# A change to a kernel

A Trainium2 kernel in raw Bass. Each change is traced through the code before it is run; then its result is given, and at the end why.

## The inputs

From the reference program:

~~~python
D_MODEL = 1024
BATCH = 1
SEQ = 256
DEPTH = 1
N_META = 16
EPS = 1e-6
MLA_HEADS = 8
Q_LORA = 384
KV_LORA = 256
QK_NOPE = 64
QK_ROPE = 32
V_DIM = 64
ROPE_BASE = 10000.0
Q_BLOCK = 128
LRU_WIDTH = D_MODEL
LRU_BLOCKS = 8
LRU_BW = LRU_WIDTH // LRU_BLOCKS
CONV_WIDTH = 4
LRU_C = 8.0
N_EXPERTS = 32
TOP_K = 4
D_FF = D_MODEL
SWIGLU_ALPHA = 1.702
SWIGLU_LIMIT = 7.0
EXPERT_BLOCK = 128
OFF_CQ = 0
OFF_CKV = OFF_CQ + Q_LORA
OFF_KR = OFF_CKV + KV_LORA
OFF_RX = OFF_KR + QK_ROPE
OFF_RG = OFF_RX + LRU_WIDTH
OFF_GATE = OFF_RG + LRU_WIDTH
D_IN = OFF_GATE + 2 * D_MODEL
kernel_name = 'hybrid_mla_rglru_moe_meta'
_drawn_inputs = setup_inputs
def setup_inputs(seed: int = 0) -> dict:
    key = jax.random.key(seed)
    ks = jax.random.split(key, 32)
    f32 = jnp.float32
    def nrm(k, shape, scale):
        return jax.random.normal(k, shape, f32) * scale
    def gain(k, shape):
        return 1.0 + 0.01 * jax.random.normal(k, shape, f32)
    L = DEPTH
    a0 = jax.random.uniform(ks[13], (L, LRU_WIDTH), f32, 0.9, 0.999)
    return {
        'x': nrm(ks[0], (BATCH, SEQ, D_MODEL), 1.0),
        'meta_tokens': nrm(ks[1], (N_META, D_MODEL), 1.0),
        'norm_mix_g': gain(ks[2], (L, D_MODEL)),
        'w_in': nrm(ks[3], (L, D_MODEL, D_IN), D_MODEL ** -0.5),
        'b_gate': nrm(ks[4], (L, 2 * D_MODEL), 0.02),
        'q_norm_g': gain(ks[5], (L, Q_LORA)),
        'w_uq': nrm(ks[6], (L, Q_LORA, MLA_HEADS * (QK_NOPE + QK_ROPE)), Q_LORA ** -0.5),
        'kv_norm_g': gain(ks[7], (L, KV_LORA)),
        'w_ukv': nrm(ks[8], (L, KV_LORA, MLA_HEADS * (QK_NOPE + V_DIM)), KV_LORA ** -0.5),
        'w_ao': nrm(ks[9], (L, MLA_HEADS * V_DIM, D_MODEL), (MLA_HEADS * V_DIM) ** -0.5),
        'conv_w': nrm(ks[10], (L, CONV_WIDTH, LRU_WIDTH), CONV_WIDTH ** -0.5),
        'conv_b': nrm(ks[11], (L, LRU_WIDTH), 0.02),
        'w_rg_a': nrm(ks[12], (L, LRU_BLOCKS, LRU_BW, LRU_BW), LRU_BW ** -0.5),
        'b_rg_a': nrm(ks[14], (L, LRU_WIDTH), 0.02),
        'w_rg_x': nrm(ks[15], (L, LRU_BLOCKS, LRU_BW, LRU_BW), LRU_BW ** -0.5),
        'b_rg_x': nrm(ks[16], (L, LRU_WIDTH), 0.02),
        'rg_lambda': jnp.log(a0) - jnp.log1p(-a0),
        'w_ro': nrm(ks[17], (L, LRU_WIDTH, D_MODEL), LRU_WIDTH ** -0.5),
        'w_out': nrm(ks[18], (L, D_MODEL, D_MODEL), D_MODEL ** -0.5),
        'norm_ffn_g': gain(ks[19], (L, D_MODEL)),
        'w_router': nrm(ks[20], (L, D_MODEL, N_EXPERTS), D_MODEL ** -0.5),
        'b_router': nrm(ks[21], (L, N_EXPERTS), 0.01),
        'w_up': nrm(ks[22], (L, N_EXPERTS, D_MODEL, 2 * D_FF), D_MODEL ** -0.5),
        'b_up': nrm(ks[23], (L, N_EXPERTS, 2 * D_FF), 0.02),
        'w_down': nrm(ks[24], (L, N_EXPERTS, D_FF, D_MODEL), D_FF ** -0.5),
        'b_down': nrm(ks[25], (L, N_EXPERTS, D_MODEL), 0.02),
        'norm_final_g': gain(ks[26], (D_MODEL,)),
    }
def setup_inputs(seed=0):
    import zlib
    import numpy as np
    out = dict(_drawn_inputs(seed))
    spreads = {}
    factors = {'b_gate': 3.245,
     'q_norm_g': 4.503,
     'kv_norm_g': 3.686,
     'b_rg_a': 33.802,
     'b_rg_x': 13.977,
     'b_up': 5.218,
     'b_down': 20.99,
     'norm_final_g': 176.431,
     'conv_b': 3.084,
     'norm_ffn_g': 3.097,
     'b_router': 4.33}
    for name, (base, spread) in spreads.items():
        noise = np.random.default_rng([zlib.crc32(name.encode()), seed]).standard_normal(out[name].shape)
        drawn = base * np.exp(spread * noise) if base else spread * noise
        out[name] = __import__('jax').numpy.asarray(drawn.astype(out[name].dtype))
    for name, factor in factors.items():
        out[name] = (out[name] * factor).astype(out[name].dtype)
    return out
~~~

## The kernel

This version passes the check below. Parts that the changes do not touch are left out, as marked.

~~~python
import math
from contextlib import ExitStack
import numpy as np
import concourse.bass as bass
from concourse import mybir
F32 = mybir.dt.float32
I32 = mybir.dt.int32
ALU = mybir.AluOpType
ACT = mybir.ActivationFunctionType
AX_X = mybir.AxisListType.X
P = 128
D = 1024
N_META = 16
SEQ = 256
T = SEQ + N_META
EPS = 1e-6
HEADS = 8
Q_LORA, KV_LORA = 384, 256
NOPE, ROPE, VD = 64, 32, 64
# ... lines 20 to 23 left out
E = 32
# ... lines 25 to 29 left out
OFF_KR = OFF_CKV + KV_LORA
OFF_RX = OFF_KR + ROPE
OFF_RG = OFF_RX + D
OFF_GATE = OFF_RG + D
KT = D // P
QT = Q_LORA // P
KVT = KV_LORA // P
TT = SEQ // P
# ... lines 38 to 43 left out
BLOCKS = SEQ // CAP
UNROLL = 4
GROUPS = E // UNROLL
PER_EXPERT = 12
NCOL = E * BLOCKS + UNROLL
# ... lines 49 to 55 left out
NVEC = _n
CA = {}
# ... lines 58 to 61 left out
NCA = _n
# ... lines 63 to 68 left out
def constants():
# ... lines 70 to 87 left out
    n = np.arange(NCOL)
    b[:E, slice(*CB["pick"])] = (n[None, :] % E == np.arange(E)[:, None])
# ... lines 90 to 103 stand in the diff
M0 = len(LOADS)
def layer(nc, x_in, meta_in, vec_in, ca_in, cb_in, w_in, w_uq, w_ukv, w_ao, w_rg_a, w_rg_x, w_ro, w_out,
          norm_ffn_g, w_router, b_router, w_up, b_up, w_down, b_down, norm_final_g, out):
    with ExitStack() as ctx:
        def sb(name, shape, dt=F32):
            return ctx.enter_context(nc.sbuf_tensor(name, shape, dt))
        def sem(name):
            return ctx.enter_context(nc.semaphore(name))
        ring = sb("ring", [P, SLOTS, SLOT])
        X = sb("X", [P, TT, D])
        ca = sb("ca", [P, NCA])
# ... lines 115 to 117 left out
        work = sb("work", [P, WORK])
        ps = ctx.enter_context(nc.psum_tensor("ps", [P, 8, 512], F32))
        at = [0]
        def view(n, start=None):
            a = at[0] if start is None else start
            if start is None:
                at[0] += n
            assert a + n <= WORK, (a, n)
            return work[:, a:a + n]
# ... lines 127 to 129 left out
        vtok = view(3 * 512).rearrange("p (k n) -> p k n", k=3)
        cq_at = at[0]
        cq = view(QT * SEQ).rearrange("p (k t) -> p k t", k=QT)
        ckv_at = at[0]
        ckv = view(KVT * T).rearrange("p (k t) -> p k t", k=KVT)
        oT = view(4 * SEQ).rearrange("p (k t) -> p k t", k=4)
        rg_at = at[0]
# ... lines 137 to 140 left out
        av = view(2 * T).rearrange("p (k t) -> p k t", k=2)
# ... lines 142 to 147 stand in the diff
        xs = view(3 * D, rg_at).rearrange("p (k d) -> p k d", k=3)
        metab = view(D, rg_at + 3 * D)
        sqq = view(QT * SEQ, rg_at + 4 * D - 768).rearrange("p (k t) -> p k t", k=QT)
        sqk = view(KVT * T, cq_at + 1312).rearrange("p (k t) -> p k t", k=KVT)
# ... lines 152 to 171 stand in the diff
        gpickT = view(2 * TT * P).rearrange("p (b i t) -> p b i t", b=2, i=TT)
# ... lines 173 to 176 left out
        sg = view(512)
# ... lines 178 to 190 stand in the diff
        ident = ca[:, slice(*CA["ident"])]
        ones = ca[:, slice(*CA["ones"])]
        maskc = ca[:, slice(*CA["mask"])]
# ... lines 194 to 213 left out
        hbg = col(16)
        sp = col(32)
        ssx = col(3)
        rsx = col(3)
# ... lines 218 to 226 left out
        esum = col(2)
# ... lines 228 to 235 stand in the diff
        vecT_done, vec_ready, softplus_in, sp_exp = sem("vecT_done"), sem("vec_ready"), sem("softplus_in"), sem("sp_exp")
        x_sumsq, x_var, x_std, xs_ready = sem("x_sumsq"), sem("x_var"), sem("x_std"), sem("xs_ready")
        proj_done, proj_read = sem("proj_done"), sem("proj_read")
        lora_sq, lora_sum, lora_var, lora_std, lora_ready = (sem(n) for n in
                                                             ("lora_sq", "lora_sum", "lora_var", "lora_std", "lora_ready"))
        krot_done, qrot_done, rope_ready, rope_read = (sem(n) for n in
                                                       ("krot_done", "qrot_done", "rope_ready", "rope_read"))
        scores_done, rowmax_ready, exp_done, probs_ready = (sem(n) for n in
                                                            ("scores_done", "rowmax_ready", "exp_done", "probs_ready"))
        scores_read, probsT_done, probsT_ready, attn_done, attn_ready = (sem(n) for n in
            ("scores_read", "probsT_done", "probsT_ready", "attn_done", "attn_ready"))
        conv_ready, gelu_arg, gelu_tanh, lru_arg, lru_sqrt, gelu_free, y_ready_s, gates_used = (sem(n) for n in
            ("conv_ready", "gelu_arg", "gelu_tanh", "lru_arg", "lru_sqrt", "gelu_free", "y_ready_s", "gates_used"))
        branch_done, branch_read, h_ready = (sem(n) for n in
                                                       ("branch_done", "branch_read", "h_ready"))
        h_sumsq, h_var, h_std, xn2_ready, xn2T_done, xn2T_ready = (sem(n) for n in
            ("h_sumsq", "h_var", "h_std", "xn2_ready", "xn2T_done", "xn2T_ready"))
        logits_done, gexp_done, mask_ready, pos_done, gate_ready, gateT_done, gateT_ready, bdn_done = (
            sem(n) for n in ("logits_done", "gexp_done", "mask_ready", "pos_done", "gate_ready",
                             "gateT_done", "gateT_ready", "bdn_done"))
        flag_ready = sem("flag_ready")
        route_ready, gather_done, xe_ready, xeT_done, xeT_ready = (sem(n) for n in
            ("route_ready", "gather_done", "xe_ready", "xeT_done", "xeT_ready"))
        gpickT_done, gpickT_ready, hidden_read, glu_ready, sig_done, act_ready = (sem(n) for n in
            ("gpickT_done", "gpickT_ready", "hidden_read", "glu_ready", "sig_done", "act_ready"))
        actT_done, actT_ready, y_ready, scat_done, scat_added = (sem(n) for n in
# ... lines 262 to 291 stand in the diff
            return [(t, min(P, nk(b) - P * t)) for t in range(3) if nk(b) > P * t]
        @block.sync
        def _(spe):
# ... lines 295 to 301 stand in the diff
            for n, (kind, a, w) in enumerate(LOADS):
                s = n % SLOTS
                if n >= SLOTS:
                    spe.wait_ge(weights_used, n - SLOTS + 1)
# ... lines 306 to 325 left out
            def expert_loads(it, i):
                for u in range(UNROLL):
                    for c in range(PER_EXPERT):
# ... lines 329 to 331 left out
                        if c < KT:
                            src = w_up[0, i * UNROLL + u, P * c:P * c + P, :]
                            dst = ring[:, s, :]
                        else:
                            r = 2 * P * (c - KT)
                            src = w_down[0, i * UNROLL + u, r:r + 2 * P, :].rearrange("(k p) n -> p k n", p=P)
# ... lines 338 to 347 left out
            for i in range(TT):
                spe.wait_ge(fin_ready, i + 1)
                spe.dma_start(out[0, P * i:P * i + P, :], X[:, i, :]).then_inc(out_stored, 16)
# ... lines 351 to 366 stand in the diff
            def settle(ins):
                if owed[0]:
                    ins.then_inc(weights_used, owed[0])
                    owed[0] = 0
            def slot_of(n):
                return n % SLOTS
            def wait_load(n):
                s = slot_of(n)
                total = sum(32 if LOADS[m][0] == "gates" else 16 for m in range(s, n + 1, SLOTS))
                pe.wait_ge(slot_loaded[s], total)
            def wslot(n, k):
                return ring[:, slot_of(n), :].rearrange("p (k n) -> p k n", k=k)
            load_at = {}
            for n, (kind, a, w) in enumerate(LOADS):
# ... lines 381 to 389 stand in the diff
                        return n, c - a, LOADS[n][2]
            def project(job, c, width, lo, hi, part=0, last=False):
                n, o, w = in_cols(c)
                wait_load(n)
                b = begin(job)
                wv = ring[:, slot_of(n), 0:KT * w].rearrange("p (k n) -> p k n", k=KT)
                for k in range(KT):
                    ins = nc.tensor.matmul(ps[part:part + width, b, 0:hi - lo], wv[:, k, o:o + width],
                                           xnT[:, k, lo:hi], start=(k == 0), stop=(k == KT - 1))
                    if k == 0:
                        settle(ins)
                ins.then_inc(proj_done, 1)
                if last:
                    owed[0] += 1
# ... lines 404 to 425 left out
            for k in range(KVT):
                ins = nc.tensor.matmul(ps[:, 5, 0:T], ones, sqk[:, k, :], start=(k == 0), stop=(k == KVT - 1))
# ... lines 428 to 433 stand in the diff
                wait_load(n)
                b = begin(("q", h))
                wv = ring[:, slot_of(n), 0:QT * 384].rearrange("p (k n) -> p k n", k=QT)
# ... lines 437 to 447 left out
            wv = wslot(n, KVT)
# ... lines 449 to 456 left out
            for t in range(3):
                b = begin(("v", t))
                m = min(P, T - P * t)
                for k in range(KVT):
                    ins = nc.tensor.matmul(ps[0:m, b, :].rearrange("p (h d) -> p h d", h=HEADS),
                                           ckv[:, k, P * t:P * t + m],
                                           wv[:, k, :].rearrange("p (h d) -> p h d", h=HEADS)[:, :, NOPE:P],
# ... lines 464 to 471 stand in the diff
            for g in range(4):
                nc.tensor.matmul(ps[NOPE:QD, 4 + g, :].rearrange("p (h t) -> p h t", h=2), rotm,
                                 qh[NOPE:QD, 2 * g:2 * g + 2, :], start=True, stop=True).then_inc(qrot_done, 1)
            def attention_step(s):
                if s < NU:
                    h, b = UNITS[s]
                    if s == 0:
                        pe.wait_ge(rope_ready, 5)
                        pe.wait_ge(proj_read, JOB[("v", 2)] + 1)
                    if s >= 2:
# ... lines 482 to 496 stand in the diff
                    pe.wait_ge(probsT_ready, r + 1)
                    if r >= 1:
                        pe.wait_ge(attn_ready, r)
# ... lines 500 to 508 stand in the diff
                wv = ring[:, slot_of(n), 0:4 * P].rearrange("p (g k n) -> p g k n", g=2, k=2)
                for g, name in ((0, "ra"), (1, "ri")):
# ... lines 511 to 521 left out
            for p in range(1, 4):
                for name, off, lo in (("rx", OFF_RX, 0), ("rg", OFF_RG, N_META)):
                    for k in range(2):
                        i = 2 * p + k
                        project((name, i), off + P * i, P, lo, T, last=(k == 1))
                        if (name, i) in step_after:
                            attention_step(step_after[(name, i)])
                lru_gates(p)
            n_out = [0]
# ... lines 531 to 558 stand in the diff
                if p == 0:
                    pe.wait_ge(y_ready_s, 4)
                for i in range(2):
                    b = branch_begin()
                    for k in range(KT):
                        ins = nc.tensor.matmul(ps[:, b, 0:SEQ], wv[:, k, P * i:P * i + P], gel[:, k, :],
                                               start=(k == 0), stop=(k == KT - 1))
                        if k == 0:
# ... lines 567 to 594 stand in the diff
                ins = nc.tensor.matmul(ps[:, i, 0:E], ones[0:1, :], brt[0:1, :], start=False, stop=True)
# ... lines 596 to 601 left out
            nc.tensor.matmul(ps[:, 3, 0:E], ones, selm[:, 1, :], start=False, stop=True).then_inc(pos_done, 1)
# ... lines 603 to 699 left out
            for i in range(TT):
# ... lines 701 to 705 left out
                ins.then_inc(last_scat, 1)
        @block.scalar
        def _(act):
            chain = [0]
            def link(ins):
# ... lines 711 to 719 stand in the diff
                                 accum_out=ssx[0:N_META, 2:3]).then_inc(x_sumsq, 1)
            act.wait_ge(x_var, 1)
            nc.scalar.activation(rsx, ssx, ACT.Sqrt).then_inc(x_std, 1)
            act.wait_ge(softplus_in, 1)
            nc.scalar.activation(sp[:, 0:8], sp[:, 0:8], ACT.Exp, scale=-1.0).then_inc(sp_exp, 1)
            act.wait_ge(vec_ready, 1)
# ... lines 726 to 732 stand in the diff
                elif kind == "cq":
                    ins = nc.scalar.activation(cq[:, i, :], ps[:, b, 0:SEQ], ACT.Copy)
# ... lines 735 to 751 left out
                elif kind == "rg":
                    if i >= 2:
                        act.wait_ge(gelu_free, i // 2)
                    ins = nc.scalar.activation(xg[:, i % 2, :], ps[:, b, 0:SEQ], ACT.Copy)
                elif kind == "ra":
                    if i >= 2:
                        act.wait_ge(y_ready_s, i // 2)
# ... lines 759 to 773 stand in the diff
                    return
                b = UNITS[s][1]
                act.wait_ge(rowmax_ready, s + 1)
                nc.scalar.activation(S[:, s % 2, 0:nk(b)], S[:, s % 2, 0:nk(b)], ACT.Exp, bias=nmx[:, s % 2:s % 2 + 1],
                                     accum_out=sm[:, s % 2:s % 2 + 1]).then_inc(exp_done, 1)
            def gelu(p):
                act.wait_ge(gelu_arg, p + 1)
                nc.scalar.activation(ug, ug, ACT.Tanh, scale=GELU_C).then_inc(gelu_tanh, 1)
            def decay(p):
# ... lines 783 to 785 left out
                for k in range(2):
                    i = 2 * p + k
                    nc.scalar.activation(av[:, k, :], tr[:, k, :], ACT.Exp, bias=hc[:, i:i + 1], scale=hc[:, i:i + 1])
                    ins = nc.scalar.activation(th[:, k, :], tr[:, k, :], ACT.Tanh, bias=nhc[:, i:i + 1],
                                               scale=nhc[:, i:i + 1])
                ins.then_inc(lru_tanh, 1)
                act.wait_ge(lru_arg, p + 1)
                nc.scalar.activation(th, th, ACT.Sqrt, scale=0.25).then_inc(lru_sqrt, 1)
            for job in jobs:
                read(job)
                if job == ("rx", 1):
# ... lines 797 to 804 stand in the diff
                    decay(job[1] // 2)
            for i in range(TT):
                act.wait_ge(h_ready, i + 1)
                nc.scalar.activation(sqx[:, i, :], X[:, i, :], ACT.Square, accum_out=ss2[:, i:i + 1]).then_inc(h_sumsq, 1)
# ... lines 809 to 815 stand in the diff
            for i in range(TT):
                act.wait_ge(mask_ready, i + 1)
                nc.scalar.activation(lg[:, i, :], lg[:, i, :], ACT.Exp, bias=nm1[:, i:i + 1]).then_inc(gexp_done, 1)
            act.wait_ge(gateT_done, 1)
            nc.scalar.activation(gateT[0:E, :], ps[0:E, 4, 0:SEQ], ACT.Copy).then_inc(gateT_ready, 1)
# ... lines 821 to 855 left out
        def _(dve):
            chain = [0]
            def link(ins):
                chain[0] += 1
                ins.then_inc(dve_chain, 1)
# ... lines 861 to 866 stand in the diff
            link(V.tensor_scalar(sp[:, 8:16], lam, -1.0, None, ALU.mult))
            V.tensor_tensor(sp[:, 0:8], sp[:, 8:16], lam, ALU.max).then_inc(softplus_in, 1)
# ... lines 869 to 881 stand in the diff
            link(V.tensor_tensor(sp[:, 16:24], sp[:, 0:8], sp[:, 16:24], ALU.mult))
# ... lines 883 to 932 left out
            link(V.tensor_tensor(kh[NOPE:QD, 0, :], kh[NOPE:QD, 0, :], cosT, ALU.mult))
# ... lines 934 to 939 stand in the diff
                dve.wait_ge(qrot_done, g + 1)
# ... lines 941 to 944 left out
                if g < 3:
                    ins.then_inc(rope_ready, 1)
# ... lines 947 to 957 stand in the diff
                                       op0=ALU.add, op1=ALU.mult).then_inc(gelu_free, 1)
            def recur_arg(p):
                dve.wait_ge(proj_read, JOB[("ri", 2 * p + 1)] + 1)
                V.scalar_tensor_tensor(out=ti, in0=ti, scalar=1.0, in1=xc, op0=ALU.add, op1=ALU.mult)
                dve.wait_ge(lru_tanh, p + 1)
                link(V.tensor_tensor(tr, av, av, ALU.mult))
                V.scalar_tensor_tensor(out=th, in0=tr, scalar=1.0, in1=th, op0=ALU.add, op1=ALU.mult).then_inc(lru_arg, 1)
# ... lines 965 to 986 left out
            def softmax_out(s):
# ... lines 988 to 991 left out
                V.tensor_scalar(S[:, k, 0:nk(b)], S[:, k, 0:nk(b)], rsm[:, k:k + 1], None, ALU.mult).then_inc(probs_ready, 1)
            def attention_step(s):
                if s < NU:
                    softmax_in(s)
                if 1 <= s <= NU:
# ... lines 997 to 1004 stand in the diff
                    t, m = kts[-1]
                    V.tensor_copy(PT[0:m, r % 2, t, :], ps[0:m, 6, P * t:P * t + P]).then_inc(probsT_ready, 1)
                if s >= 2:
                    r = s - 2
# ... lines 1009 to 1018 stand in the diff
                if kind == "rg" and i % 2 == 1:
                    gelu_arg_of(i // 2)
                if job in step_after:
                    attention_step(step_after[job])
                if kind == "rg" and i % 2 == 1:
                    gelu_end(i // 2)
# ... lines 1025 to 1047 stand in the diff
            dve.wait_ge(h_sumsq, 2)
# ... lines 1049 to 1058 stand in the diff
                t8 = top8[:, 8 * i:8 * i + 8]
                link(V.max(t8, lg[:, i, :]))
# ... lines 1061 to 1139 left out
            for i in range(TT):
# ... lines 1141 to 1146 stand in the diff
                dve.wait_ge(f_std, i + 1)
                link(V.reciprocal(rsf[:, i:i + 1], rsf[:, i:i + 1]))
# ... lines 1149 to 1168 left out
~~~

## The check

Each version is built for the chip and then run in the instruction-level simulator with its race detector on. The run must end, and the outputs must be finite and agree with the reference within bounds. A version can fail by a data race, a semaphore race, a deadlock, NaN or inf, wrong values, a read of memory that it has not written, or a refusal by the build. The simulator fills memory that was never written with NaN and refuses most reads of bytes that still belong to an earlier tile.

## Change 1, to the kernel above

~~~diff
--- before.py
+++ after.py
@@ -90,14 +90,14 @@
     b[:, slice(*CB["block_base"])] = CAP * (n // E)
     return a, b
 def mixer_loads():
-    loads = [("in", 0, 256), ("in", 256, 256), ("in", 512, 160), ("in", OFF_RX, 256),
-             ("uq", 0, 384), ("uq", 384, 384), ("ukv", 0, 1024), ("in", OFF_RG, 256), ("gates", 0, 2)]
+    loads = [("in", 0, 256), ("in", 256, 256), ("in", 512, 160), ("in", OFF_RX, 256), ("in", OFF_RG, 256),
+             ("uq", 0, 384), ("uq", 384, 384), ("ukv", 0, 1024), ("gates", 0, 2)]
     for p in range(1, 4):
         loads += [("in", OFF_RX + 256 * p, 256), ("in", OFF_RG + 256 * p, 256), ("gates", 2 * p, 2)]
+    for p in range(4):
+        loads += [("in", OFF_GATE + D + 256 * p, 256), ("ro", 256 * p, 256)]
     for h in range(2):
         loads += [("in", OFF_GATE + 512 * h, 256), ("in", OFF_GATE + 512 * h + 256, 256), ("ao", 512 * h, 512)]
-    for p in range(4):
-        loads += [("in", OFF_GATE + D + 256 * p, 256), ("ro", 256 * p, 256)]
     loads += [("out", 2 * r, 2) for r in range(4)]
     return loads
 LOADS = mixer_loads()
@@ -142,6 +142,7 @@
         th = view(2 * T).rearrange("p (k t) -> p k t", k=2)
         xg = view(2 * SEQ).rearrange("p (k t) -> p k t", k=2)
         ug = view(2 * SEQ).rearrange("p (k t) -> p k t", k=2)
+        gel_at = at[0]
         gel = view(KT * SEQ).rearrange("p (k t) -> p k t", k=KT)
         PT = view(2 * 384, cq_at).rearrange("p (b k q) -> p b k q", b=2, k=3)
         S = view(2 * T, ckv_at).rearrange("p (b t) -> p b t", b=2)
@@ -152,20 +153,29 @@
         rq = view(SEQ, rg_at + 1100)
         rk = view(T, rg_at + 1100 + SEQ)
         ropeu = view(2 * SEQ, rg_at + 1700).rearrange("p (k t) -> p k t", k=2)
-        m_at = KT * T
-        vec_rows = view(P, m_at)[0:NVEC, :]
-        mT = view(KT * SEQ, m_at).rearrange("p (k t) -> p k t", k=KT)
-        ta = view(4 * SEQ, m_at + 2048).rearrange("p (k t) -> p k t", k=4)
+        q_at = KT * T
+        vec_rows = view(P, q_at)[0:NVEC, :]
+        mT = view(KT * SEQ, rg_at).rearrange("p (k t) -> p k t", k=KT)
+        ta = view(4 * SEQ, rg_at + 2 * (T + 3) + 10 * T).rearrange("p (k t) -> p k t", k=4)
         at[0] = 0
+        xn2 = view(TT * D).rearrange("p (i d) -> p i d", i=TT)
+        gfin = view(D)
+        posm = view(TT * NCOL).rearrange("p (i n) -> p i n", i=TT)
+        gate = view(TT * NCOL).rearrange("p (i n) -> p i n", i=TT)
+        gateT = view(SEQ)
+        lg = view(TT * E).rearrange("p (i e) -> p i e", i=TT)
+        selm = view(TT * E).rearrange("p (i e) -> p i e", i=TT)
+        tmp = view(6 * E).rearrange("p (k e) -> p k e", k=6)
+        assert at[0] <= q_at + HEADS * SEQ
+        at[0] = q_at + HEADS * SEQ
+        gffn = view(D)
+        wr = view(KT * E).rearrange("p (k e) -> p k e", k=KT)
+        brt = view(E)
         cb = view(NCB)
-        xn2 = view(TT * D).rearrange("p (i d) -> p i d", i=TT)
-        gffn = view(D)
         bup = view(2 * F)
         bdn = view(D)
-        wr = view(KT * E).rearrange("p (k e) -> p k e", k=KT)
-        brt = view(E)
-        posm = view(TT * NCOL).rearrange("p (i n) -> p i n", i=TT)
-        gate = view(TT * NCOL).rearrange("p (i n) -> p i n", i=TT)
+        assert at[0] <= ckv_at + KVT * T
+        at[0] = ckv_at + KVT * T
         sel = view(2 * CAP).rearrange("p (b t) -> p b t", b=2)
         pick = view(TT * CAP).rearrange("p (i t) -> p i t", i=TT)
         gpick = view(TT * P).rearrange("p (i t) -> p i t", i=TT)
@@ -178,13 +188,9 @@
         act_h = view(512)
         actT = view(512).rearrange("p (j t) -> p j t", j=4)
         y = view(512)
-        gateT = view(SEQ)
-        lg = view(TT * E).rearrange("p (i e) -> p i e", i=TT)
-        selm = view(TT * E).rearrange("p (i e) -> p i e", i=TT)
-        tmp = view(6 * E).rearrange("p (k e) -> p k e", k=6)
-        gfin = view(D)
-        xn2T_at = at[0]
-        xn2T = view(KT * SEQ).rearrange("p (k t) -> p k t", k=KT)
+        assert at[0] <= gel_at
+        xn2T_at = gel_at
+        xn2T = view(KT * SEQ, xn2T_at).rearrange("p (k t) -> p k t", k=KT)
         sqx = view(TT * D, xn2T_at).rearrange("p (i d) -> p i d", i=TT)
         sqf = sqx
         flag_i = sb("flag_i", [1, 1], I32)
@@ -228,8 +234,8 @@
         cmax = col(2)
         ssf = col(2)
         rsf = col(2)
-        const_in, vec_in_s, x_in_s, meta_in_s, moe_in = (sem(n) for n in
-                                                         ("const_in", "vec_in_s", "x_in_s", "meta_in_s", "moe_in"))
+        const_in, vec_in_s, x_in0, x_in1, meta_in_s, moe_in = (sem(n) for n in
+                                                         ("const_in", "vec_in_s", "x_in0", "x_in1", "meta_in_s", "moe_in"))
         slot_loaded = [sem(f"slot_loaded{s}") for s in range(SLOTS)]
         weights_used = sem("weights_used")
         dve_chain, act_chain = sem("dve_chain"), sem("act_chain")
@@ -262,30 +268,27 @@
             ("actT_done", "actT_ready", "y_ready", "scat_done", "scat_added"))
         f_sumsq, f_var, f_std, fin_ready, out_stored = (sem(n) for n in
                                                         ("f_sumsq", "f_var", "f_std", "fin_ready", "out_stored"))
-        lru_tanh, last_added, last_scat, xs_read, ssx_set, hc_ready, lin_ready = (sem(n) for n in
-            ("lru_tanh", "last_added", "last_scat", "xs_read", "ssx_set", "hc_ready", "lin_ready"))
+        gfin_in, out_done, lru_tanh, last_added, last_scat, xs_read, ssx_set, hc_ready, lin_ready = (sem(n) for n in
+            ("gfin_in", "out_done", "lru_tanh", "last_added", "last_scat", "xs_read", "ssx_set", "hc_ready", "lin_ready"))
         block = ctx.enter_context(nc.Block())
         jobs = []
         jobs += [("xT", i) for i in range(KT)]
         jobs += [("cq", i) for i in range(QT)] + [("ckv", i) for i in range(KVT)] + [("kr", 0)]
-        jobs += [("rx", 0), ("rx", 1)]
+        jobs += [("rx", 0), ("rx", 1), ("rg", 0), ("rg", 1)]
         jobs += [("q", h) for h in range(HEADS)] + [("k", h) for h in range(HEADS)] + [("v", i) for i in range(3)]
-        jobs += [("rg", 0), ("rg", 1), ("ra", 0), ("ra", 1), ("ri", 0), ("ri", 1)]
+        jobs += [("ra", 0), ("ra", 1), ("ri", 0), ("ri", 1)]
         for p in range(1, 4):
             for kinds in (("rx", "rg"), ("ra", "ri")):
                 jobs += [(kind, i) for kind in kinds for i in (2 * p, 2 * p + 1)]
-        jobs += [("ga", i) for i in range(4)] + [("ga", i) for i in range(4, 8)]
-        jobs += [("gr", i) for i in range(8)]
+        jobs += [("gr", i) for i in range(8)] + [("ga", i) for i in range(8)]
         JOB = {job: n for n, job in enumerate(jobs)}
         UNITS = [(h, b) for h in range(HEADS) for b in range(TT)]
         NU = len(UNITS)
         step_after = {}
-        slots_for_steps = [j for j in jobs if j[0] in ("rx", "rg") and j[1] >= 2] + \
-            [("ra", 2), ("ri", 2), ("ra", 4), ("ri", 4), ("ra", 6), ("ri", 6)]
-        slots_for_steps.sort(key=lambda j: JOB[j])
+        hosts = [(kind, i) for p in range(1, 4) for kind in ("rx", "rg") for i in (2 * p, 2 * p + 1)]
+        hosts += [("gr", i) for i in range(6)]
         for s in range(NU + 2):
-            step_after[slots_for_steps[s]] = s
-        assert len(slots_for_steps) >= NU + 2
+            step_after[hosts[s]] = s
         def nk(b):
             return N_META + P * (b + 1)
         def ktiles(b):
@@ -295,7 +298,7 @@
             for k in range(3):
                 src = x_in[0, P * k:P * k + P, :] if k < 2 else meta_in[:, :]
                 if k < 2:
-                    spe.dma_start(X[:, k, :], src).then_inc(x_in_s, 16)
+                    spe.dma_start(X[:, k, :], src).then_inc((x_in0, x_in1)[k], 16)
                 else:
                     spe.dma_start(metab[0:N_META, :], src).then_inc(meta_in_s, 16)
             kview = w_in[0].rearrange("(k p) n -> p k n", p=P)
@@ -351,16 +354,15 @@
             spe.wait_ge(out_stored, 16 * TT)
         @block.gpsimd
         def _(pool):
-            pool.dma_start(ca[:, :], ca_in[:, :]).then_inc(const_in, 16)
-            pool.dma_start(vec_rows, vec_in[:, :]).then_inc(vec_in_s, 16)
-            pool.wait_ge(h_ready, TT)
+            pool.wait_ge(attn_ready, NU)
             pool.dma_start(gffn, norm_ffn_g[0:1, :].broadcast_to([P, D])).then_inc(moe_in, 16)
             pool.dma_start(wr, w_router[0].rearrange("(k p) e -> p k e", p=P)).then_inc(moe_in, 16)
             pool.dma_start(brt[0:1, :], b_router[0:1, :]).then_inc(moe_in, 16)
             pool.dma_start(cb, cb_in[:, :]).then_inc(moe_in, 16)
             pool.dma_start(bup[0:E, :], b_up[0]).then_inc(moe_in, 16)
             pool.dma_start(bdn[0:E, :], b_down[0]).then_inc(moe_in, 16)
-            pool.dma_start(gfin, norm_final_g.rearrange("(a d) -> a d", a=1).broadcast_to([P, D])).then_inc(moe_in, 16)
+            pool.wait_ge(h_ready, TT)
+            pool.dma_start(gfin, norm_final_g.rearrange("(a d) -> a d", a=1).broadcast_to([P, D])).then_inc(gfin_in, 16)
         @block.tensor
         def _(pe):
             owed = [0]
@@ -381,9 +383,9 @@
                 load_at[(kind, a)] = n
             def begin(job):
                 n = JOB[job]
-                if n >= 4:
-                    pe.wait_ge(proj_read, n - 3)
-                return n % 4
+                if n >= 3:
+                    pe.wait_ge(proj_read, n - 2)
+                return n % 3
             def in_cols(c):
                 for (kind, a), n in load_at.items():
                     if kind == "in" and a <= c < a + LOADS[n][2]:
@@ -428,6 +430,8 @@
             ins.then_inc(lora_sum, 1)
             pe.wait_ge(proj_read, JOB[("kr", 0)] + 1)
             nc.tensor.matmul(ps[NOPE:QD, 6, 0:T], rotm, kh[NOPE:QD, 0, :], start=True, stop=True).then_inc(krot_done, 1)
+            project(("rg", 0), OFF_RG, P, N_META, T)
+            project(("rg", 1), OFF_RG + P, P, N_META, T, last=True)
             pe.wait_ge(lora_ready, 1)
             for h in range(HEADS):
                 n = load_at[("uq", 384 * (h // 4))]
@@ -464,8 +468,6 @@
                                            start=(k == 0), stop=(k == KVT - 1))
                 ins.then_inc(proj_done, 1)
             owed[0] += 1
-            project(("rg", 0), OFF_RG, P, N_META, T)
-            project(("rg", 1), OFF_RG + P, P, N_META, T, last=True)
             pe.wait_ge(proj_read, JOB[("q", HEADS - 1)] + 1)
             pe.wait_ge(rope_ready, 1)
             pe.wait_ge(lora_var, 2)
@@ -482,15 +484,6 @@
                         pe.wait_ge(scores_read, s - 1)
                     nc.tensor.matmul(ps[:, 4 + s % 2, 0:nk(b)], qh[0:QD, h, P * b:P * b + P], kh[0:QD, h, 0:nk(b)],
                                      start=True, stop=True).then_inc(scores_done, 1)
-                if 1 <= s <= NU:
-                    r = s - 1
-                    b = UNITS[r][1]
-                    pe.wait_ge(probs_ready, r + 1)
-                    if r >= 1:
-                        pe.wait_ge(probsT_ready, r)
-                    for t, m in ktiles(b):
-                        ins = nc.tensor.transpose(ps[0:m, 6, P * t:P * t + P], S[:, r % 2, P * t:P * t + m], ident)
-                    ins.then_inc(probsT_done, 1)
                 if s >= 2:
                     r = s - 2
                     h, b = UNITS[r]
@@ -500,9 +493,16 @@
                     o = VD * (h % 2)
                     kts = ktiles(b)
                     for t, m in kts:
-                        ins = nc.tensor.matmul(ps[o:o + VD, 7, 0:P], vtok[0:m, t, VD * h:VD * h + VD],
+                        ins = nc.tensor.matmul(ps[o:o + VD, 6, 3 * P:4 * P], vtok[0:m, t, VD * h:VD * h + VD],
                                                PT[0:m, r % 2, t, :], start=(t == 0), stop=(t == kts[-1][0]))
                     ins.then_inc(attn_done, 1)
+                if 1 <= s <= NU:
+                    r = s - 1
+                    b = UNITS[r][1]
+                    pe.wait_ge(probs_ready, r + 1)
+                    for t, m in ktiles(b):
+                        ins = nc.tensor.transpose(ps[0:m, 6, P * t:P * t + P], S[:, r % 2, P * t:P * t + m], ident)
+                    ins.then_inc(probsT_done, 1)
             def lru_gates(p):
                 n = load_at[("gates", 2 * p)]
                 wait_load(n)
@@ -531,28 +531,14 @@
             def branch_begin():
                 d = n_out[0]
                 n_out[0] += 1
-                if d >= 4:
-                    pe.wait_ge(branch_read, d - 3)
-                return 4 + d % 4
-            pe.wait_ge(attn_ready, NU)
-            for g in range(2):
-                for i in range(4 * g, 4 * g + 4):
-                    project(("ga", i), OFF_GATE + P * i, P, N_META, T, last=(i % 2 == 1))
-                n = load_at[("ao", 512 * g)]
-                wait_load(n)
-                wv = wslot(n, 4)
-                for i in range(4):
-                    b = branch_begin()
-                    for k in range(4):
-                        ins = nc.tensor.matmul(ps[:, b, 0:SEQ], wv[:, k, P * i:P * i + P], oT[:, k, :],
-                                               start=(k == 0), stop=(k == 3))
-                        if k == 0:
-                            settle(ins)
-                    ins.then_inc(branch_done, 1)
-                owed[0] += 1
+                if d >= 2:
+                    pe.wait_ge(branch_read, d - 1)
+                return (3, 7)[d % 2]
             for p in range(4):
                 for i in (2 * p, 2 * p + 1):
                     project(("gr", i), OFF_GATE + D + P * i, P, N_META, T, last=(i % 2 == 1))
+                    if ("gr", i) in step_after:
+                        attention_step(step_after[("gr", i)])
                 n = load_at[("ro", 256 * p)]
                 wait_load(n)
                 wv = wslot(n, KT)
@@ -567,28 +553,50 @@
                             settle(ins)
                     ins.then_inc(branch_done, 1)
                 owed[0] += 1
+            for g in range(2):
+                for i in range(4 * g, 4 * g + 4):
+                    project(("ga", i), OFF_GATE + P * i, P, N_META, T, last=(i % 2 == 1))
+                n = load_at[("ao", 512 * g)]
+                wait_load(n)
+                wv = wslot(n, 4)
+                pe.wait_ge(attn_ready, NU)
+                for i in range(4):
+                    b = branch_begin()
+                    for k in range(4):
+                        ins = nc.tensor.matmul(ps[:, b, 0:SEQ], wv[:, k, P * i:P * i + P], oT[:, k, :],
+                                               start=(k == 0), stop=(k == 3))
+                        if k == 0:
+                            settle(ins)
+                    ins.then_inc(branch_done, 1)
+                owed[0] += 1
             pe.wait_ge(proj_read, len(jobs))
-            for r in range(4):
-                n = load_at[("out", 2 * r)]
-                wait_load(n)
-                wv = wslot(n, 2)
-                pe.wait_ge(branch_read, 8 + 2 * r + 2)
-                for k in range(2):
-                    for i in range(TT):
+            pe.wait_ge(branch_read, 15)
+            for i in range(TT):
+                for r in range(4):
+                    n = load_at[("out", 2 * r)]
+                    if i == 0:
+                        wait_load(n)
+                        if r == 3:
+                            pe.wait_ge(branch_read, 16)
+                    wv = wslot(n, 2)
+                    for k in range(2):
                         for c in range(2):
                             ins = nc.tensor.matmul(ps[:, 2 * i + c, :], mT[:, 2 * r + k, P * i:P * i + P],
                                                    wv[:, k, 512 * c:512 * c + 512],
                                                    start=(r == 0 and k == 0), stop=(r == 3 and k == 1))
-                            if k == 0:
+                            if i == 0 and k == 0 and c == 0:
                                 settle(ins)
-                ins.then_inc(weights_used, 1)
+                    if i == 1:
+                        ins.then_inc(weights_used, 1)
+                if i == 0:
+                    ins.then_inc(out_done, 1)
             for i in range(TT):
                 pe.wait_ge(xn2_ready, i + 1)
                 for k in range(KT):
                     ins = nc.tensor.transpose(ps[:, 4 + k // 2, SEQ * (k % 2) + P * i:SEQ * (k % 2) + P * i + P],
                                               xn2[:, i, P * k:P * k + P], ident)
             ins.then_inc(xn2T_done, 1)
-            pe.wait_ge(xn2T_ready, 1)
+            pe.wait_ge(xn2T_ready, 2)
             for i in range(TT):
                 for k in range(KT):
                     nc.tensor.matmul(ps[:, i, 0:E], xn2T[:, k, P * i:P * i + P], wr[:, k, :], start=(k == 0), stop=False)
@@ -711,9 +719,10 @@
                 chain[0] += 1
                 ins.then_inc(act_chain, 1)
                 act.wait_ge(act_chain, chain[0])
-            act.wait_ge(x_in_s, 32)
-            for i in range(TT):
-                nc.scalar.activation(xs[:, i, :], X[:, i, :], ACT.Square, accum_out=ssx[:, i:i + 1]).then_inc(x_sumsq, 1)
+            act.dma_start(vec_rows, vec_in[:, :]).then_inc(vec_in_s, 16)
+            act.dma_start(ca[:, :], ca_in[:, :]).then_inc(const_in, 16)
+            act.wait_ge(x_in0, 16)
+            nc.scalar.activation(xs[:, 0, :], X[:, 0, :], ACT.Square, accum_out=ssx[:, 0:1]).then_inc(x_sumsq, 1)
             act.wait_ge(meta_in_s, 16)
             act.wait_ge(ssx_set, 1)
             nc.scalar.activation(xs[0:N_META, 2, :], metab[0:N_META, :], ACT.Square,
@@ -726,7 +735,7 @@
             def read(job):
                 n = JOB[job]
                 kind, i = job
-                b = n % 4
+                b = n % 3
                 act.wait_ge(proj_done, n + 1)
                 if kind == "xT":
                     ins = nc.scalar.activation(xnT[:, i, :], ps[:, b, 0:T], ACT.Copy, scale=v("norm_mix_g", i))
@@ -759,15 +768,15 @@
                     ins = nc.scalar.activation(tr[:, i % 2, :], ps[:, b, 0:T], ACT.Tanh, bias=hba[:, i:i + 1], scale=0.5)
                 elif kind == "ri":
                     ins = nc.scalar.activation(ti[:, i % 2, :], ps[:, b, 0:T], ACT.Tanh, bias=hbx[:, i:i + 1], scale=0.5)
-                elif kind == "ga":
+                elif kind == "gr":
                     if i == 0:
-                        act.wait_ge(attn_ready, NU)
+                        act.wait_ge(gelu_free, 4)
                     if i >= 4:
                         act.wait_ge(branch_read, i - 3)
-                    ins = nc.scalar.activation(ta[:, i % 4, :], ps[:, b, 0:SEQ], ACT.Tanh, bias=hbg[:, i:i + 1], scale=0.5)
+                    ins = nc.scalar.activation(ta[:, i % 4, :], ps[:, b, 0:SEQ], ACT.Tanh, bias=hbg[:, 8 + i:9 + i], scale=0.5)
                 else:
                     act.wait_ge(branch_read, 4 + i + 1)
-                    ins = nc.scalar.activation(ta[:, i % 4, :], ps[:, b, 0:SEQ], ACT.Tanh, bias=hbg[:, 8 + i:9 + i], scale=0.5)
+                    ins = nc.scalar.activation(ta[:, i % 4, :], ps[:, b, 0:SEQ], ACT.Tanh, bias=hbg[:, i:i + 1], scale=0.5)
                 ins.then_inc(proj_read, 1)
             def attention_exp(s):
                 if s >= NU:
@@ -797,8 +806,8 @@
                     act.wait_ge(lora_var, 2)
                     nc.scalar.activation(rq, rq, ACT.Sqrt).then_inc(lora_std, 1)
                     nc.scalar.activation(rk, rk, ACT.Sqrt).then_inc(lora_std, 1)
-                if job[0] == "rg" and job[1] % 2 == 1:
-                    gelu(job[1] // 2)
+                if (job[0] == "rg" and job[1] % 2 == 1 and job[1] > 1) or job == ("k", 0):
+                    gelu(max(job[1], 0) // 2)
                 if job in step_after:
                     attention_exp(step_after[job])
                 if job[0] == "ri" and job[1] % 2 == 1:
@@ -809,7 +818,7 @@
             act.wait_ge(h_var, 1)
             nc.scalar.activation(rs2, ss2, ACT.Sqrt).then_inc(h_std, 1)
             act.wait_ge(xn2T_done, 1)
-            for b in range(4):
+            for b in range(2):
                 ins = nc.scalar.activation(xn2T[:, 2 * b:2 * b + 2, :],
                                            ps[:, 4 + b, :].rearrange("p (k t) -> p k t", k=2), ACT.Copy)
             ins.then_inc(xn2T_ready, 1)
@@ -861,6 +870,16 @@
                 dve.wait_ge(dve_chain, chain[0])
             V = nc.vector
             V.memset(ssx[:, 2:3], 1.0).then_inc(ssx_set, 1)
+            dve.wait_ge(x_in1, 16)
+            V.tensor_tensor_reduce(xs[:, 1, :], X[:, 1, :], X[:, 1, :], 1.0, 0.0, ALU.mult, ALU.add, ssx[:, 1:2])\
+             .then_inc(x_sumsq, 1)
+            dve.wait_ge(x_sumsq, 3)
+            V.tensor_scalar(ssx, ssx, 1.0 / D, EPS, ALU.mult, ALU.add).then_inc(x_var, 1)
+            dve.wait_ge(x_std, 1)
+            link(V.reciprocal(rsx, rsx))
+            for i in range(TT):
+                V.tensor_scalar(xs[:, i, :], X[:, i, :], rsx[:, i:i + 1], None, ALU.mult).then_inc(xs_ready, 1)
+            V.tensor_scalar(xs[0:N_META, 2, :], metab[0:N_META, :], rsx[0:N_META, 2:3], None, ALU.mult).then_inc(xs_ready, 1)
             dve.wait_ge(vecT_done, 1)
             link(V.tensor_copy(vec[:, :], ps[:, 7, 0:NVEC]))
             lam = vec[:, VEC_AT["rg_lambda"]:VEC_AT["rg_lambda"] + 8]
@@ -869,13 +888,6 @@
             V.tensor_scalar(hba, vec[:, VEC_AT["b_rg_a"]:VEC_AT["b_rg_a"] + 8], 0.5, None, ALU.mult)
             V.tensor_scalar(hbx, vec[:, VEC_AT["b_rg_x"]:VEC_AT["b_rg_x"] + 8], 0.5, None, ALU.mult)
             V.tensor_scalar(hbg, vec[:, VEC_AT["b_gate"]:VEC_AT["b_gate"] + 16], 0.5, None, ALU.mult).then_inc(vec_ready, 1)
-            dve.wait_ge(x_sumsq, 3)
-            V.tensor_scalar(ssx, ssx, 1.0 / D, EPS, ALU.mult, ALU.add).then_inc(x_var, 1)
-            dve.wait_ge(x_std, 1)
-            link(V.reciprocal(rsx, rsx))
-            for i in range(TT):
-                V.tensor_scalar(xs[:, i, :], X[:, i, :], rsx[:, i:i + 1], None, ALU.mult).then_inc(xs_ready, 1)
-            V.tensor_scalar(xs[0:N_META, 2, :], metab[0:N_META, :], rsx[0:N_META, 2:3], None, ALU.mult).then_inc(xs_ready, 1)
             dve.wait_ge(sp_exp, 1)
             link(V.tensor_scalar(sp[:, 16:24], sp[:, 0:8], 2.0, None, ALU.add))
             link(V.reciprocal(sp[:, 16:24], sp[:, 16:24]))
@@ -934,6 +946,12 @@
             link(V.tensor_tensor(kh[NOPE:QD, 0, :], kh[NOPE:QD, 0, :], ku, ALU.add))
             V.tensor_copy(kh[NOPE:QD, 1:HEADS, :], kh[NOPE:QD, 0:1, :].broadcast_to([ROPE, HEADS - 1, T]))\
              .then_inc(rope_ready, 1)
+            def gelu_arg_of(p):
+                dve.wait_ge(proj_read, JOB[("rg", 2 * p + 1)] + 1)
+                link(V.tensor_tensor(ug, xg, xg, ALU.mult))
+                link(V.tensor_scalar(ug, ug, 0.044715, 1.0, ALU.mult, ALU.add))
+                V.tensor_tensor(ug, ug, xg, ALU.mult).then_inc(gelu_arg, 1)
+            gelu_arg_of(0)
             cos2 = ca[NOPE:QD, CA["cos"][0] + N_META:CA["cos"][1]].rearrange("p (a t) -> p a t", a=1).broadcast_to([ROPE, 2, SEQ])
             sin2 = ca[NOPE:QD, CA["sin"][0] + N_META:CA["sin"][1]].rearrange("p (a t) -> p a t", a=1).broadcast_to([ROPE, 2, SEQ])
             for g in range(4):
@@ -947,11 +965,6 @@
                     dve.wait_ge(rope_ready, g + 2)
                 else:
                     ins.then_inc(rope_ready, 1)
-            def gelu_arg_of(p):
-                dve.wait_ge(proj_read, JOB[("rg", 2 * p + 1)] + 1)
-                link(V.tensor_tensor(ug, xg, xg, ALU.mult))
-                link(V.tensor_scalar(ug, ug, 0.044715, 1.0, ALU.mult, ALU.add))
-                V.tensor_tensor(ug, ug, xg, ALU.mult).then_inc(gelu_arg, 1)
             def gelu_end(p):
                 dve.wait_ge(gelu_tanh, p + 1)
                 V.scalar_tensor_tensor(out=gel[:, 2 * p:2 * p + 2, :], in0=ug, scalar=1.0, in1=xg,
@@ -997,8 +1010,6 @@
                     r = s - 1
                     kts = ktiles(UNITS[r][1])
                     dve.wait_ge(probsT_done, r + 1)
-                    if r >= 2:
-                        dve.wait_ge(attn_done, r - 1)
                     full = [t for t, m in kts if m == P]
                     V.tensor_copy(PT[:, r % 2, 0:len(full), :],
                                   ps[:, 6, 0:P * len(full)].rearrange("p (k q) -> p k q", k=len(full)))
@@ -1009,10 +1020,22 @@
                     h, b = UNITS[r]
                     o = VD * (h % 2)
                     dve.wait_ge(attn_done, r + 1)
-                    V.tensor_copy(oT[o:o + VD, h // 2, P * b:P * b + P], ps[o:o + VD, 7, 0:P]).then_inc(attn_ready, 1)
+                    V.tensor_copy(oT[o:o + VD, h // 2, P * b:P * b + P], ps[o:o + VD, 6, 3 * P:4 * P]).then_inc(attn_ready, 1)
                 if s < NU:
                     softmax_out(s)
-            for job in jobs[JOB[("rg", 0)]:]:
+            def merge_rec(i):
+                dve.wait_ge(proj_read, JOB[("gr", i)] + 1)
+                dve.wait_ge(branch_done, i + 1)
+                V.scalar_tensor_tensor(out=mT[:, i, :], in0=ta[:, i % 4, :], scalar=1.0, in1=ps[:, (3, 7)[i % 2], 0:SEQ],
+                                       op0=ALU.add, op1=ALU.mult).then_inc(branch_read, 1)
+            def merge_attn(i):
+                dve.wait_ge(proj_read, JOB[("ga", i)] + 1)
+                dve.wait_ge(branch_done, KT + i + 1)
+                link(V.scalar_tensor_tensor(out=ta[:, i % 4, :], in0=ta[:, i % 4, :], scalar=1.0,
+                                            in1=ps[:, (3, 7)[i % 2], 0:SEQ], op0=ALU.add, op1=ALU.mult))
+                V.tensor_tensor(mT[:, i, :], mT[:, i, :], ta[:, i % 4, :], ALU.add).then_inc(branch_read, 1)
+            gelu_end(0)
+            for job in jobs[JOB[("ra", 0)]:JOB[("ga", 0)]]:
                 kind, i = job
                 if kind == "rx":
                     conv(i)
@@ -1025,23 +1048,16 @@
                 if kind == "ri" and i % 2 == 1:
                     recur_arg(i // 2)
                     recur(i // 2)
-            d = 0
-            for g in range(2):
-                for i in range(4 * g, 4 * g + 4):
-                    dve.wait_ge(proj_read, JOB[("ga", i)] + 1)
-                    dve.wait_ge(branch_done, d + 1)
-                    V.scalar_tensor_tensor(out=mT[:, i, :], in0=ta[:, i % 4, :], scalar=1.0, in1=ps[:, 4 + d % 4, 0:SEQ],
-                                           op0=ALU.add, op1=ALU.mult).then_inc(branch_read, 1)
-                    d += 1
+                if kind == "gr" and i % 2 == 1:
+                    merge_rec(i - 1)
+                    merge_rec(i)
             for i in range(KT):
-                dve.wait_ge(proj_read, JOB[("gr", i)] + 1)
-                dve.wait_ge(branch_done, d + 1)
-                link(V.scalar_tensor_tensor(out=ta[:, i % 4, :], in0=ta[:, i % 4, :], scalar=1.0,
-                                            in1=ps[:, 4 + d % 4, 0:SEQ], op0=ALU.add, op1=ALU.mult))
-                V.tensor_tensor(mT[:, i, :], mT[:, i, :], ta[:, i % 4, :], ALU.add).then_inc(branch_read, 1)
-                d += 1
-            dve.wait_ge(weights_used, M0)
-            for i in range(TT):
+                merge_attn(i)
+            for i in range(TT):
+                if i == 0:
+                    dve.wait_ge(out_done, 1)
+                else:
+                    dve.wait_ge(weights_used, M0)
                 V.scalar_tensor_tensor(out=X[:, i, :].rearrange("p (c n) -> p c n", c=2), in0=ps[:, 2 * i:2 * i + 2, :],
                                        scalar=0.5, in1=X[:, i, :].rearrange("p (c n) -> p c n", c=2),
                                        op0=ALU.mult, op1=ALU.add).then_inc(h_ready, 1)
@@ -1049,10 +1065,14 @@
             V.tensor_scalar(ss2, ss2, 1.0 / D, EPS, ALU.mult, ALU.add).then_inc(h_var, 1)
             dve.wait_ge(h_std, 1)
             link(V.reciprocal(rs2, rs2))
-            dve.wait_ge(moe_in, 16 * 7)
+            dve.wait_ge(moe_in, 16 * 6)
             for i in range(TT):
                 V.scalar_tensor_tensor(out=xn2[:, i, :], in0=X[:, i, :], scalar=rs2[:, i:i + 1], in1=gffn,
                                        op0=ALU.mult, op1=ALU.mult).then_inc(xn2_ready, 1)
+            dve.wait_ge(xn2T_done, 1)
+            for b in range(2, 4):
+                ins = V.tensor_copy(xn2T[:, 2 * b:2 * b + 2, :], ps[:, 4 + b, :].rearrange("p (k t) -> p k t", k=2))
+            ins.then_inc(xn2T_ready, 1)
             dve.wait_ge(logits_done, 1)
             link(V.tensor_copy(lg, ps[:, 0:2, 0:E]))
             for i in range(TT):
@@ -1141,6 +1161,7 @@
                 dve.wait_ge(last_scat, i + 1)
                 xi = X[:, i, :].rearrange("p (c n) -> p c n", c=2)
                 V.tensor_tensor(xi, ps[:, 6:8, :], xi, ALU.add).then_inc(last_added, 1)
+            dve.wait_ge(gfin_in, 16)
             for i in range(TT):
                 dve.wait_ge(f_sumsq, i + 1)
                 V.tensor_scalar(ssf[:, i:i + 1], ssf[:, i:i + 1], 1.0 / D, EPS, ALU.mult, ALU.add).then_inc(f_var, 1)
~~~

### Trace

1. Hunks in order.
 - `mixer_loads`: RG weights precede `uq`; `ro` loads precede `ao`.
 - Views: `gel_at`; `mT` to `rg_at`, `ta` past `th`; MoE tiles re-laid over xnT/qh, then kh/vtok/cq/ckv, then `oT` up to `gel_at`; `xn2T` and `sqx` over `gel`.
 - Semaphores: `x_in0`, `x_in1`, `gfin_in`, `out_done`.
 - Jobs: rg 0/1 before q, `gr` before `ga`; hosts of attention steps replaced.
 - SP: one semaphore per x load. Pool: MoE loads after `attn_ready`, `gfin` after `h_ready`.
 - PE: projections on banks 0..2, branches on 3 and 7, attention output moved to bank 6 columns 384..511, out-projection loops swapped.
 - ACT: issues two DMAs; gate order; gelu(0) at ("k",0); half of the xn2T copies.
 - DVE: x row 1 statistics, early normalisation, new merges, other half of xn2T.

2. Load order. PE uses in 0, 256, 512, RX, RG, uq, uq, ukv, gates; then RX, RG, gates per p; then gr/ro four times; then ga, ga, ao twice; then out. This matches `LOADS` entry by entry. `weights_used` therefore still counts in load order.

3. Start-up. ACT squares X[:,0] after `x_in0`, metab after `meta_in_s` and `ssx_set`. DVE squares X[:,1] after `x_in1` into `ssx[:, 1:2]`. `dve.wait_ge(x_sumsq, 3)` needs all three increments (2 from ACT, 1 from DVE), so no subset can meet it, and DVE's own result is covered too. X[:,0] and metab reads on DVE are ordered through ACT's waits.
 Could moving this before `vecT_done` lock? ACT issues Sqrt after `x_var` before it waits `softplus_in`, and DVE reaches softplus after `x_std`. No cycle. The DMAs on the ACT queue are plain, which the Trainium skill places on HWDGE. It does not say how `tensor_tensor_reduce` orders its arguments.

4. Three projection banks. `begin` waits `proj_read >= n - 2` for n >= 3: job n-3, the last on bank n%3, was read. ACT reads `b = n % 3`. Job rg 0 has n = 8+3+2+1+2 = 16, bank 1, waiting 14, which is kr read.

5. Early rg. Take the left-out lines 127-129 as xnT, qh and kh, consistent with `q_at` and the assert: rg_at = 10272, xg at rg_at+3270, ug at +3782. `sqq` spans +3328..+4096, under xg and ug. Does ACT's xg write hit `sqq` while PE sums it? ACT waits `lora_var, 2` after ("rx",1) and before rg 0, and DVE forms that variance from PE's sums, so those reads are over. metab (+3072..+4096) was consumed before any xT.
 DVE calls `gelu_arg_of(0)` after the kh rope; ACT answers at ("k",0); DVE takes `gelu_end(0)` before its loop. PE waits directly on neither for q, k, v. `gelu_free` reaches 1 before rg 2 needs it, 4 after `gelu_end(3)`.

6. Attention in bank 6. In step s PE runs AV(s-2), then transposes of s-1. DVE in step s waits `probsT_done`, copies columns 0..383, then copies 384..511 into oT.
 Does PE write bank 6 while DVE reads? In step s+1 the first PE write is AV(s-1), after `probsT_ready` >= s and, for r >= 1, `attn_ready` >= s-1; both DVE reads of step s are then complete. Step 1: transposes(0) only; step 2: AV(0) waits `probsT_ready` 1. Step 17: AV(15), no transposes.
 The removed `pe.wait_ge(probsT_ready, r)` is replaced by AV's wait just ahead. The removed `attn_done` wait before the PT write is covered: step s-1 already waited for AV(s-3), the last reader of that PT half.
 Written-bits: AV's group finishes before the transposes, which do not accumulate, and different columns keep their data.

7. Hosts: 12 rx/rg plus 6 gr = 18 = NU + 2. At gr 1, PE does step 13 then ro 0 and 1; DVE does step 13 then `merge_rec(0)` and `(1)`. At gr 5 comes step 17. ACT's gr 4 waits `branch_read` 1, given at gr 1. PE, ACT and DVE follow one order, so no lock arises.

8. Branch banks. d waits `branch_read >= d - 1`, so d-2 was read. `(3, 7)[i % 2]` matches d for both merges, since ga starts at d = 8. `ta`: ga 0 waits 5, after `merge_rec(4)`; ga 7 waits 12, after `merge_attn(3)`. Bias columns: gr 8+i, ga i, as before.

9. mT at rg_at..+2048 overlies conv and LRU scratch. `merge_rec(0)` follows `recur(3)` on DVE, whose inputs needed ACT and PE to finish there. ta starts at 550 + 2720 = +3270, exactly xg and ug; ACT waits `gelu_free, 4`.

10. Out projection. i=0 fills banks 0,1; i=1 fills 2,3. `branch_read` 15 proves d=14 (bank 3) read and mT[6] written; r=3 waits 16 for mT[7]. `proj_read, len(jobs)` frees 0..2. DVE adds i=0 after `out_done`, reading 0,1 while PE writes 2,3; i=1 waits M0. All four out slots must be resident together, needing SLOTS >= 4; that line is left out, though 48 expert loads an iteration suggest a larger ring.

11. MoE memory. Pool writes from kh through ckv after `attn_ready, NU`: last scores, transposes and AV are over. xnT, still read by gr 6 and 7 and ga, is untouched until `gfin` and xn2, which follow `h_ready, TT` and `h_sumsq` 2. `gfin` at 2048..3072 touches xnT and qh and waits `h_ready, TT`; DVE waits `gfin_in`. `moe_in` 16*6 is the full total. sqx on gel follows all ro reads. Tiles from `oT` on follow routing.
 Do the new spaces fit? Lines 173 to 176, NCB and CAP are left out, so the asserts cannot be summed. From 9248 to gel_at = 14566 there are 5318 floats; the printed tiles take about 3072 if CAP is 64, leaving 2246.

12. xn2T. ACT copies banks 4,5 and DVE 6,7, disjoint. `xn2T_ready` 2 needs both engines; neither increment alone meets it.

13. Weighing. No printed line shows a fault. The riskiest new access is AV into bank 6 beside DVE's reads, closed by AV's `probsT_ready` and `attn_ready` waits. What remains is unseen: the layout asserts, SLOTS and the reduce call. A pass is the forecast.

Verdict before the run: it passes the check (chance of passing: 79 in 100).

### Result

The version failed with a data race.

~~~text
RaceCondition: Single-core race (core 0)
WRITE(work) without proper synchronization with prior op READ(work) which is DVE instruction #71, but this WRITE is only synchronized with DVE instructions through #65.
Prior Instruction I-3413 : DVE TensorTensor wait:S[dve_chain]>=39 out=[dt.float32@work_set+1077888:[[16800, 32], [1, 512]]] in=[dt.float32@work_set+1077888:[[16800, 32], [1, 512]], dt.float32@work_set+1087172:[[16800, 32], [1, 512]]] op=AluOpType.add  update:S[rope_ready]++1
Current Instruction I-2894 : ACT Activation wait:S[proj_done]>=40 out=[dt.float32@work_set+11910:[[16800, 128], [1, 272]]] in=[dt.float32@ps_set:[[4096, 128], [1, 272]], dt.float32@small_set+24:[[160, 128], [1, 1]], 0.5, 0] func=ActivationFunctionType.Tanh  update:S[proj_read]++1
~~~

## Why change 1 failed

Another version passed the same check. Against the failing version:

~~~diff
--- before.py
+++ after.py
@@ -152,7 +152,7 @@
         sqk = view(KVT * T, cq_at + 1312).rearrange("p (k t) -> p k t", k=KVT)
         rq = view(SEQ, rg_at + 1100)
         rk = view(T, rg_at + 1100 + SEQ)
-        ropeu = view(2 * SEQ, rg_at + 1700).rearrange("p (k t) -> p k t", k=2)
+        ropeu = view(2 * SEQ, gel_at + 6 * SEQ).rearrange("p (k t) -> p k t", k=2)
         q_at = KT * T
         vec_rows = view(P, q_at)[0:NVEC, :]
         mT = view(KT * SEQ, rg_at).rearrange("p (k t) -> p k t", k=KT)
~~~

`ropeu` and `ti` share bytes. In the message DVE reads partition 64 at 1087172 − 64·16800 = 11972, which is `rg_at + 1700` with `rg_at` = 10272; it spans 512 floats, 11972 to 12483. ACT writes 11910 to 12181. `proj_done` ≥ 40 means job 39 of the new list, ("ri", 0), so the output is `ti[:, 0, :]`. The other input, at offset 2688 = `q_at` + 512, makes the DVE add rope group g = 1.

Before the change, `gelu_arg_of(0)` ran after all four rope groups, and ACT passed `gelu(0)`, which waits `gelu_arg`, before it reached "ra" and "ri". That wait incidentally kept `ti` behind every `ropeu` read. The change puts `gelu_arg_of(0)` ahead of the rope loop, so the wait now covers only earlier DVE work, likely through #65. The only printed wait for all of rope, `rope_ready, 5`, sits in `attention_step(0)`, after the first ri jobs.

The repair moves `ropeu` to `gel_at + 6 * SEQ`, the bytes of `gel[:, 6:8, :]`, first written by `gelu_end(3)` on DVE, much later. That cures the sharing itself.

A chip could be harmed: the Trainium skill's architecture page calls unsynchronised concurrent access by parallel engines a real hazard. Rope could read tanh values, or later groups overwrite `ti` (not run).

The trace in hindsight. Step 5 went wrong. It followed "DVE calls `gelu_arg_of(0)` after the kh rope; ACT answers at ("k",0)" and tested only the `sqq` and `metab` overlays. It did not ask what the old position of `gelu_arg_of(0)`, after `for g in range(4):`, had ordered, nor place `ropeu`.

The printed views were enough: `ta`'s `rg_at + 2 * (T + 3) + 10 * T` shows 550 floats and then five 544-float buffers up to +3270. `av` and `th` are the last two, so the one before covers +1638 to +2181, and `ropeu` at +1700 to +2211 lies across it and 30 floats into `av`, which ACT writes in `decay(0)`. Step 9 even summed that total. What ACT writes there for pair 0 had to come after rope, and no printed wait before `attention_step(0)` says so.

Step 13's claim that no printed line shows a fault was therefore false. The other counts recheck, including the bank 6 waits in step 6.

To carry over. When a producer block that another engine waits on is moved ahead of other work on its engine, list what that wait also covered, and check every overlaid scratch view used by the work now behind it against that engine's later writes.
